# A change to a kernel

A Trainium2 kernel in Tile. Each change is traced through the code before it is run; then its result is given, and at the end why.

## The inputs

From the reference program:

~~~python
D_MODEL = 2048
BATCH = 1
SEQ = 256
DEPTH = 1
HEAD_DIM = 64
N_MIX_HEADS = D_MODEL // HEAD_DIM
A_HEADS = 3 * N_MIX_HEADS // 8
B_GROUPS = N_MIX_HEADS // 4
C_HEADS = N_MIX_HEADS - A_HEADS - B_GROUPS
A_WIDTH = A_HEADS * HEAD_DIM
B_WIDTH = B_GROUPS * HEAD_DIM
C_WIDTH = C_HEADS * HEAD_DIM
D_MIX = A_WIDTH + B_WIDTH + C_WIDTH
DILATED_PATTERNS = ((128, 1), (512, 4), (2048, 16))
BLOCK = 128
REL_BUCKETS = 32
REL_MAX_DISTANCE = 2048
CHUNK = 128
W_LORA = 64
A_LORA = 64
G_LORA = 256
C_LORA = W_LORA + A_LORA + G_LORA
C_IN_COLS = 3 * C_WIDTH + C_LORA
RWKV_GN_EPS = 64e-5
MEM_TOKENS = 256
MEM_HEADS = 4
MEM_HEAD_DIM = 128
MEM_INNER = MEM_HEADS * MEM_HEAD_DIM
D_FF = 5632
CONV_WIDTH = 3
IN_COLS = 3 * A_WIDTH + 2 * B_WIDTH + C_IN_COLS
NORM_EPS = 1e-6
NEG_INF = -1e30
kernel_name = 'hybrid_dilated_sgu_rwkv7_block'
_drawn_inputs = setup_inputs
def setup_inputs(seed: int = 0) -> dict:
    key = jax.random.key(seed)
    keys = jax.random.split(key, 40)
    counter = [0]
    def nxt():
        kk = keys[counter[0]]
        counter[0] += 1
        return kk
    def nrm(shape, scale=1.0):
        return scale * jax.random.normal(nxt(), shape, jnp.float32)
    def gain(shape):
        return 1.0 + nrm(shape, 0.1)
    L = DEPTH
    return {
        'x': nrm((BATCH, SEQ, D_MODEL)),
        'mem': nrm((BATCH, MEM_TOKENS, D_MODEL)),
        'rel_bias_table': nrm((REL_BUCKETS, A_HEADS), 0.5),
        'sandwich_gains': gain((L, 6, D_MODEL)),
        'mem_src_gain': gain((L, D_MODEL)),
        'w_in': nrm((L, D_MODEL, IN_COLS), D_MODEL ** -0.5),
        'w_out': nrm((L, D_MIX, D_MODEL), D_MIX ** -0.5),
        'attn_out_gain': gain((L, A_WIDTH)),
        'sgu_norm_gain': gain((L, B_WIDTH)),
        'sgu_w': nrm((L, B_GROUPS, CHUNK, CHUNK), CHUNK ** -0.5),
        'sgu_b': gain((L, B_GROUPS, CHUNK)),
        'sgu_out_gain': gain((L, B_WIDTH)),
        'rwkv_mu': jax.random.uniform(nxt(), (L, C_IN_COLS), jnp.float32),
        'rwkv_w0': nrm((L, C_WIDTH), 0.5),
        'rwkv_w_up': nrm((L, W_LORA, C_WIDTH), W_LORA ** -0.5),
        'rwkv_a0': nrm((L, C_WIDTH), 0.1),
        'rwkv_a_up': nrm((L, A_LORA, C_WIDTH), A_LORA ** -0.5),
        'rwkv_g_up': nrm((L, G_LORA, C_WIDTH), G_LORA ** -0.5),
        'rwkv_k_k': gain((L, C_WIDTH)),
        'rwkv_k_a': gain((L, C_WIDTH)),
        'rwkv_r_k': nrm((L, C_HEADS, HEAD_DIM), 0.1),
        'rwkv_ln_gain': gain((L, C_WIDTH)),
        'rwkv_ln_bias': nrm((L, C_WIDTH), 0.01),
        'mem_wq': nrm((L, D_MODEL, MEM_INNER), D_MODEL ** -0.5),
        'mem_wkv': nrm((L, D_MODEL, 2 * MEM_INNER), D_MODEL ** -0.5),
        'mem_wo': nrm((L, MEM_INNER, D_MODEL), MEM_INNER ** -0.5),
        'ffn_w_up': nrm((L, D_MODEL, 2 * D_FF), D_MODEL ** -0.5),
        'ffn_conv_w': nrm((L, CONV_WIDTH, 2 * D_FF), CONV_WIDTH ** -0.5),
        'ffn_conv_b': nrm((L, 2 * D_FF), 0.01),
        'ffn_w_down': nrm((L, D_FF, D_MODEL), D_FF ** -0.5),
    }
def setup_inputs(seed=0):
    import zlib
    import numpy as np
    out = dict(_drawn_inputs(seed))
    spreads = {}
    factors = {'rwkv_a0': 3.41, 'rwkv_k_k': 8.0, 'rwkv_ln_bias': 8.0, 'ffn_conv_b': 7.985}
    for name, (base, spread) in spreads.items():
        noise = np.random.default_rng([zlib.crc32(name.encode()), seed]).standard_normal(out[name].shape)
        drawn = base * np.exp(spread * noise) if base else spread * noise
        out[name] = jnp.asarray(drawn.astype(out[name].dtype))
    for name, factor in factors.items():
        out[name] = (out[name] * factor).astype(out[name].dtype)
    return out
~~~

## The kernel

This version passes the check below. Parts that the changes do not touch are left out, as marked.

~~~python
import math
from contextlib import ExitStack
import numpy as np
import concourse.bacc as bacc
import concourse.bass as bass
import concourse.tile as tile
from concourse import mybir
from concourse.bass_utils import run_bass_kernel_spmd
from concourse.masks import make_identity
F32 = mybir.dt.float32
F32R = mybir.dt.float32r
U32 = mybir.dt.uint32
AF = mybir.ActivationFunctionType
ALU = mybir.AluOpType
AX = mybir.AxisListType
PSUM = bass.MemoryType.PSUM
P = 128
D = 2048
S = 256
KT = D // P
A_HEADS = 12
A_W = 768
B_W = 512
C_W = 768
COL_Q, COL_K, COL_V = 0, 768, 1536
COL_BU, COL_BG = 2304, 2816
COL_C = 3328
COL_CR, COL_CK, COL_CV = COL_C, COL_C + 768, COL_C + 1536
COL_LO = COL_C + 2304
D_FF = 5632
FT = D_FF // P
KAPPA = math.exp(-0.5)
NEG = -1e30
REL_BUCKETS = 32
REL_MAX_DISTANCE = 2048
# ... lines 36 to 53 left out
    def __init__(self, per):
        self.per = per
        self.hi = []
        self.lo = []
    def h(self, k):
        return self.hi[k // self.per][:, k % self.per, :]
    def l(self, k):
        return self.lo[k // self.per][:, k % self.per, :]
class Concat:
    def __init__(self, parts):
        self.parts = parts
    def _at(self, k):
        for x, n in self.parts:
            if k < n:
                return x, k
            k -= n
    def h(self, k):
        x, i = self._at(k)
        return x.h(i)
    def l(self, k):
        x, i = self._at(k)
        return x.l(i)
AHEAD = 1500
RAW = 1024
RAW_BUFS = 4
UNIT = 2.6
SUBST = 3.0
TAIL = 3
PEC = 0.15
PE_ENGINE = mybir.EngineType.PE
WAIT = object()
class Lanes:
    def __init__(self, tc):
        self.tc = tc
        self.lanes = []
        self.t = 0.0
        self.last = None
    def add(self, gen):
        self.lanes.append([gen, self.t])
# ... lines 93 to 111 left out
    def advance(self, dt):
        self.t += dt
        for lane in list(self.lanes):
            while lane in self.lanes and lane[1] <= self.t and self.step(lane):
                pass
    def drain(self, until):
        while not until():
            n = 0
            for lane in sorted(self.lanes, key=lambda x: x[1])[:]:
                n += self.step(lane)
                if until():
                    return
            assert n or until(), ("lanes are stuck", [(l[0].gi_frame.f_lineno, l[0].gi_yieldfrom.gi_frame.f_lineno if l[0].gi_yieldfrom else 0) for l in self.lanes])
def hybrid_block(tc, a, out, dbg=None):
    nc = tc.nc
    dbg = dbg or {}
    with ExitStack() as ctx:
        cp = ctx.enter_context(tc.tile_pool(name="cp", bufs=1))
        wp = ctx.enter_context(tc.tile_pool(name="wp", bufs=1))
        hp = ctx.enter_context(tc.tile_pool(name="hp", bufs=1))
        dp = ctx.enter_context(tc.tile_pool(name="dp", bufs=1, space=bass.MemoryType.DRAM))
        pp = ctx.enter_context(tc.tile_pool(name="pp", bufs=1, space=PSUM))
        L = Lanes(tc)
        uid = [0]
        def nm(s):
            uid[0] += 1
            return f"{s}_{uid[0]}"
        def mk(pool, tag, bufs, shape=(P, 512), dt=F32):
            t = pool.tile(list(shape), dt, tag=tag, bufs=bufs, name=nm(tag))
            return t
        def view(t_, **kw):
            keys = " ".join(kw)
            return t_.rearrange(f"p ({keys}) -> p {keys}", **kw)
        def mmps():
            return mk(pp, "mm", 4)
        def auxp():
            return mk(pp, "auxp", 2)
        def auxq():
            return mk(pp, "auxq", 2)
        def small(n, tag="small", bufs=16):
            return mk(cp, tag, bufs, (P, 16))[:, :n]
        def dump(key, ap):
            if key in dbg:
                nc.sync.dma_start(dbg[key], ap)
        early = {}
        def raw_load(src, k0, nk, c0, nco, ahead=AHEAD):
            if (k0, nk, c0, nco) in early:
                return early.pop((k0, nk, c0, nco))
            raw = mk(wp, "raw", RAW_BUFS, (P, RAW))
            rv = raw[:, :nk * nco].rearrange("p (k c) -> p k c", k=nk)
            with tc.high_priority(offset=ahead):
                nc.sync.dma_start(rv, src[k0 * P:(k0 + nk) * P, c0:c0 + nco]
                                  .rearrange("(k p) c -> p k c", p=P))
            return rv
        def split(rv, nk, nco):
            hi = mk(wp, "hi", 3, (P, 1024), F32R)
            lo = mk(wp, "lo", 3, (P, 1024), F32R)
            hv = hi[:, :nk * nco].rearrange("p (k c) -> p k c", k=nk)
            lv = lo[:, :nk * nco].rearrange("p (k c) -> p k c", k=nk)
            with tc.high_priority(offset=AHEAD):
                nc.scalar.copy(hv, rv)
                with tc.issue_after(gcopy.ins):
                    nc.vector.tensor_tensor(lv, rv, hv.bitcast(F32), op=ALU.subtract)
            return hv, lv
        def units(src, kts, c0, nco):
            per_raw = RAW // nco
            per = 1024 // nco
            i = 0
            while i < len(kts):
# ... lines 181 to 188 left out
                i += n
        def wstat(src, c0, nco, X, kts=None):
            kts = kts or list(range(KT))
            nt = nco // P
# ... lines 193 to 207 left out
            return [p[:, :S] for p in ps]
        def xstat(src, kts, c0, nco, X, ps, first=True, last=True, tail=1):
            nk = len(kts)
            hold = []
# ... lines 212 to 232 left out
        def rstd_of(ss, n, mean, eps):
            t = small(n)
            nc.vector.tensor_scalar(t, ss, mean, eps, op0=ALU.mult, op1=ALU.add)
            return rsqrt(t, n)
        def rsqrt(t, n):
            r = small(n)
            last_pow[0] = nc.gpsimd.tensor_tensor(r, t, mhalf[:, :n], op=ALU.pow)
            return r
        def first_sums(part):
            s = small(1, "fs", 4)
            nc.vector.tensor_reduce(s, part[:, :3], axis=AX.X, op=ALU.add)
            nc.vector.tensor_scalar(s, s, 1.0 / D, 1e-6, op0=ALU.mult, op1=ALU.add)
            return s
        def row_rstd(part, s):
            t = small(1)
            nc.vector.scalar_tensor_tensor(t, part[:, 3:4], 1.0 / D, s, op0=ALU.mult, op1=ALU.add)
            return rsqrt(t, 1)
        def bcast_row(vec, new, eng=None):
            ts = []
            for c in range(vec.shape[0] // 512):
                t = new()
                (eng or nc.gpsimd).dma_start(t, vec[c * 512:(c + 1) * 512].partition_broadcast(P))
                ts.append(t)
            return ts
        def put_hi_lo(hi, lo, ps, scale=None):
            if scale is None:
                r = nc.scalar.copy(hi, ps)
                nc.vector.tensor_tensor(lo, ps, hi.bitcast(F32), op=ALU.subtract)
            else:
                r = nc.scalar.activation(hi, ps, AF.Copy, scale=scale)
                nc.vector.scalar_tensor_tensor(lo, ps, scale, hi.bitcast(F32), op0=ALU.mult,
                                               op1=ALU.subtract)
            return r
        def transposed(X, src, gcol, new):
            for j in range(KT // 2):
# ... lines 268 to 280 left out
                yield 1.5
        def row_factors(src, tmp, pins=(None,) * 4):
            r = mk(cp, "rs", 3, (P, 2))
            part = mk(cp, "rpart", 2, (P, 8))
# ... lines 285 to 294 left out
        def over_rows(r):
            ps = auxp()
            for t in range(2):
                nc.tensor.matmul(ps[:, t * P:(t + 1) * P], lhsT=r[:, t:t + 1].to_broadcast([P, P]), rhs=ident,
                                 start=True, stop=True)
            row = mk(cp, "rrow", 1, (P, S))
            nc.vector.tensor_copy(row, ps[:, :S])
            return row
        def load_rows(src, new, eng, second=None):
            r = [[], []]
            for c in range(4):
                if second and c == 1:
                    second()
                for t in range(2):
                    g = new()
                    eng.dma_start(g, src[t * P:(t + 1) * P, c * 512:(c + 1) * 512])
                    r[t].append(g)
            return r
        def hbuf():
            return mk(hp, "h", 16, dt=F32R)
        def hbuf32():
            return mk(hp, "h", 16)
# ... lines 317 to 319 left out
        sp = start.enter_context(tc.tile_pool(name="sp", bufs=1))
        grow = sp.tile([4 * KT, P], F32, name="grow")
# ... lines 322 to 324 left out
            def first_weights():
                early[0, 8, COL_LO, P] = raw_load(a["w_in"][0], 0, 8, COL_LO, P, 0)
            xt = load_rows(x2d, lambda: mk(sp, "x", 8), nc.sync, first_weights)
        mhalf = cp.tile([P, 24], F32, name="mhalf")
        nc.vector.memset(mhalf, -0.5)
        nc.scalar.activation(small(1), mhalf[:, :1], AF.Square)
        with tc.high_priority(offset=4 * AHEAD):
            ident = cp.tile([P, P], F32, name="ident")
            make_identity(nc, ident)
            gpar = cp.tile([P, 4 * KT], F32, name="gpar")
# ... lines 335 to 337 left out
        def gcol(n):
            return lambda k: gpar[:, n * KT + k:n * KT + k + 1]
# ... lines 340 to 346 left out
        blk = cp.tile([P, P], F32, name="blk")
# ... lines 348 to 350 left out
        cmask = cp.tile([P, 2, P], F32, name="cmask")
# ... lines 352 to 357 left out
        center = cp.tile([P, P], F32, name="center")
        nc.vector.scalar_tensor_tensor(center, blk, -1.0 / 64, ident, op0=ALU.mult, op1=ALU.add)
        NPR = 69
        prow = sp.tile([P, P], F32, name="prow")
# ... lines 362 to 372 left out
        par = cp.tile([P, NPR], F32, name="par")
        ps = auxp()
        nc.tensor.transpose(ps[:, :NPR], prow[:NPR, :], ident[:NPR, :NPR])
        nc.vector.tensor_copy(par, ps[:, :NPR])
        omu = cp.tile([P, 21], F32, name="omu")
        nc.vector.tensor_scalar(omu, par[:, 0:21], -1.0, 1.0, op0=ALU.mult, op1=ALU.add)
        oka = cp.tile([P, 6], F32, name="oka")
        nc.vector.tensor_scalar(oka, par[:, off["k_a"]:off["k_a"] + 6], -1.0, 1.0, op0=ALU.mult, op1=ALU.add)
        def pcol(key, i):
            return par[:, off[key] + i:off[key] + i + 1]
        tab = sp.tile([REL_BUCKETS, A_HEADS], F32, name="tab")
        nc.sync.dma_start(tab, a["rel_bias_table"])
        oneh = sp.tile([REL_BUCKETS, 384], F32, name="oneh")
        nc.sync.dma_start(oneh, a["c_onehot"])
        lnc = sp.tile([A_HEADS, 384], F32, name="lnc")
        nc.sync.dma_start(lnc, a["c_lncount"])
        ps = auxp()
        nc.tensor.matmul(ps[:A_HEADS, :384], lhsT=tab, rhs=oneh, start=True, stop=True)
        nc.vector.tensor_tensor(lnc, ps[:A_HEADS, :384], lnc, op=ALU.add)
        toep = dp.tile([A_HEADS, 384], F32, name="toep")
        nc.gpsimd.dma_start(toep, lnc)
        NF = 2 * FT
        cw = cp.tile([P, 4, NF], F32, name="cw")
        crow = sp.tile([P, 4, P], F32, name="crow")
        nc.sync.dma_start(crow[:NF, 0:3, :], a["ffn_conv_w"][0].rearrange("j (n p) -> n j p", p=P))
        nc.sync.dma_start(crow[:NF, 3, :], a["ffn_conv_b"][0].rearrange("(n p) -> n p", p=P))
        ps = auxp()
# ... lines 400 to 405 left out
        mp = mixer.enter_context(tc.tile_pool(name="mp", bufs=1))
        rstack = ExitStack()
        rp = rstack.enter_context(tc.tile_pool(name="rp", bufs=1))
        BN = rp.tile([P, 24, P], F32, name="BN")
        BR = rp.tile([P, 24, P], F32, name="BR")
# ... lines 411 to 414 left out
        def colt():
            return mk(mp, "col", 8)
        def et():
            return mk(rp, "et", 4)
        room = {"col": 8, "v": 3}
        def take(tag, n=1):
            L.drain(lambda: room[tag] >= n)
            room[tag] -= n
        def give(tag, n=1):
            room[tag] += n
        def ca():
            return mk(rp, "ca", 6)
        def nat():
            return mk(rp, "nat", 6)
        def s1():
            return mk(rp, "s1", 8, (P, 256))
        def k4():
            return mk(rp, "k4", 2, (P, 1024))
        def big():
            t = mk(rp, "ze", 1, (P, 3072))
            with tc.issue_after(first_pow.ins):
                nc.gpsimd.memset(t, 0.0)
            return t
        def vt():
            return mk(mp, "v", 3, (P, 516))
        def oct_():
            return mk(mp, "oc", 6, (P, 516))
        def ocr():
            return view(mk(mp, "oc", 6, (P, 516), F32R)[:, :512], k=2, t=S)
        def shifted(ps, dst, col):
            z = mk(mp, "z", 2, (P, S))
            nc.vector.tensor_tensor(z, ps, xrow, op=ALU.mult)
            nc.scalar.activation(dst, z, AF.Copy, scale=omu[:, col:col + 1])
            nc.vector.scalar_tensor_tensor(dst[:, 1:], z[:, :S - 1], par[:, col:col + 1], dst[:, 1:],
                                           op0=ALU.mult, op1=ALU.add)
        zl = rp.tile([P, S], F32, name="zl")
        zg = rp.tile([P, 2, S], F32, name="zg")
        lg = rp.tile([P, C_W], F32, name="lg")
# ... lines 453 to 459 left out
        def masked(dst, ps, w):
            n = dst.shape[1]
            nc.vector.copy_predicated(dst, msk[:, w:w + 1, :].to_broadcast([P, n, P]), view(ps, n=n, t=P))
        def decays():
            sgs, As = [], []
            for i in range(3):
# ... lines 466 to 469 left out
                A = ca()
# ... lines 471 to 485 left out
            for i in range(3):
                E = oct_()
# ... lines 488 to 501 left out
        def scores(ops, new):
            ps = [new(), new()]
            for n, (l, r, t0) in enumerate(ops):
                for e in range(2):
                    pr = slice(64 * e, 64 * e + 64)
                    nc.tensor.matmul(ps[e][:, n * P:(n + 1) * P], lhsT=l[pr, t0:t0 + P],
                                     rhs=r[pr, t0:t0 + P], start=True, stop=True)
            return ps
        def keys(i):
# ... lines 511 to 513 left out
            K = got["K", i]
# ... lines 515 to 531 left out
            F = et()
# ... lines 533 to 542 left out
            KK = ca()
# ... lines 544 to 557 left out
        def copy2(b, dst, src):
            if b % 2:
                nc.vector.tensor_copy(dst, src)
            else:
                nc.scalar.copy(dst, src)
        def inverse():
# ... lines 564 to 571 left out
            X = k4()
            nc.vector.transpose(X, Dg)
            T = k4()
            nc.scalar.copy(T, X)
            nc.gpsimd.memset(T[:, 0:1024:33], 1.0)
            ZE = big()
            ZE = view(ZE, l=24, t=P)
# ... lines 579 to 610 left out
            for g0 in (0, 3):
                G = {g: ZE[:, g * 4:g * 4 + 4, :] for g in range(g0, g0 + 3)}
# ... lines 613 to 630 left out
        def values(i):
# ... lines 632 to 634 left out
            K, R, KK = got["K", i], got["R", i], got["KK", i]
# ... lines 636 to 663 left out
            V = got["V", i]
# ... lines 665 to 679 left out
            nc.gpsimd.tensor_tensor(view(bt, c=2, d=256), view(bt, c=2, d=256),
                                    lb[:, None, :].to_broadcast([P, 2, 256]), op=ALU.add)
            yield 2.5
            give("v")
            got["prep", i] = (K, A, KK, R, Vn, bt, fac)
        ocT = Packed(2)
        for i in range(3):
            ocT.hi.append(None)
            ocT.lo.append(None)
        def state(i):
            while ("prep", i) not in got or "KM" not in got:
                yield WAIT
            K, A, KK, R, Vn, bt, fac = got["prep", i]
            KM = got["KM"][:, i]
            gu = ca()
            gu3 = view(gu, k=2, c=256)
            nc.gpsimd.dma_start(gu3, a["rwkv_g_up"][0][:, i * 256:(i + 1) * 256]
                                .rearrange("(k p) c -> p k c", p=P))
            hv, lv = ocr(), ocr()
            ocT.hi[i] = hv
            ocT.lo[i] = lv
            S0 = None
            for c in range(2):
                hc = i * 8 + c * 4
                ps = scores([(K, rh, q * S + c * P) for q in range(2) for rh in (KK, R)], auxq)
                for e in range(2):
                    nc.vector.copy_predicated(KM[:, e::2].rearrange("p h w t -> p h (w t)"),
                                              msk.rearrange("p w t -> p (w t)")[:, None, :]
                                              .to_broadcast([P, 2, 256]), view(ps[e], h=2, x=256))
                if c == 0:
                    KBn = et()
                    ps = auxq()
                    for q, src in ((0, K), (1, A)):
                        for t in range(2):
                            nc.tensor.transpose(ps[:, q * 256 + t * P:q * 256 + (t + 1) * P],
                                                src[:, t * S:t * S + P], ident)
                    nc.scalar.copy(KBn, ps)
                else:
                    give("col")
                yield 2.2
                ps = auxq()
                for q in range(2):
                    if c:
                        nc.tensor.matmul(ps[:, q * P:(q + 1) * P], lhsT=KK[:, q * S + P:q * S + S],
                                         rhs=S0[:, q * P:(q + 1) * P], start=True, stop=False)
                    for h in (2 * q, 2 * q + 1):
                        nc.tensor.matmul(ps[:, h * 64:(h + 1) * 64], lhsT=KM[:, h, 0, :],
                                         rhs=Vn[:, c * 256 + h * 64:c * 256 + (h + 1) * 64],
                                         start=(c == 0), stop=(c == 0 or h % 2 == 1))
                Rr = s1()
                nc.scalar.copy(Rr, ps[:, :256])
                yield 1.0
# ... lines 732 to 737 left out
                U = s1()
                nc.scalar.copy(U, ps[:, :256])
                yield 1.0
                S0n = None
                if c == 0:
                    ps = auxq()
                    for t in range(2):
                        o = ps[:, t * P:(t + 1) * P]
                        nc.tensor.matmul(o, lhsT=KBn[:, t * P:(t + 1) * P], rhs=Vn[:, t * P:(t + 1) * P],
                                         start=True, stop=False)
                        nc.tensor.matmul(o, lhsT=KBn[:, 256 + t * P:256 + (t + 1) * P],
                                         rhs=U[:, t * P:(t + 1) * P], start=False, stop=True)
                    S0n = s1()
                    for t in range(2):
                        nc.vector.scalar_tensor_tensor(S0n[:, t * P:(t + 1) * P], ps[:, t * P:(t + 1) * P],
                                                       fac[:, t:t + 1], blk, op0=ALU.mult, op1=ALU.mult)
                py = auxp()
                for q in range(2):
                    if c:
                        nc.tensor.matmul(py[:, q * P:(q + 1) * P], lhsT=R[:, q * S + P:q * S + S],
                                         rhs=S0[:, q * P:(q + 1) * P], start=True, stop=False)
                    for h in (2 * q, 2 * q + 1):
                        o = py[:, h * 64:(h + 1) * 64]
                        nc.tensor.matmul(o, lhsT=KM[:, h, 1, :],
                                         rhs=Vn[:, c * 256 + h * 64:c * 256 + (h + 1) * 64],
                                         start=(c == 0), stop=False)
                        nc.tensor.matmul(o, lhsT=BR[:, hc + h, :], rhs=U[:, h * 64:(h + 1) * 64],
                                         start=False, stop=(c == 0 or h % 2 == 1))
                S0 = S0n
                L.add(outputs(i, c, py, bt, gu3, hv, lv))
                if c:
                    give("col")
                yield 0.5
        def outputs(i, c, py, bt, gu3, hv, lv):
            yc = s1()
            var = small(4, "smq", 8)
            for h in range(4):
                s = slice(h * 64, (h + 1) * 64)
                nc.scalar.activation(yc[:, s], py[:, s], AF.Square, accum_out=var[:, h:h + 1])
            nc.vector.tensor_scalar(var, var, 1.0 / 64, 64e-5, op0=ALU.mult, op1=ALU.add)
            rs = small(4, "smq", 8)
            nc.gpsimd.tensor_tensor(rs, var, mhalf[:, :4], op=ALU.pow)
            for h in range(4):
                s = slice(h * 64, (h + 1) * 64)
                nc.vector.scalar_tensor_tensor(yc[:, s], py[:, s], rs[:, h:h + 1],
                                               lg[:, i * 256 + h * 64:i * 256 + (h + 1) * 64],
# ... lines 784 to 786 left out
            while "zg" not in got:
                yield WAIT
            pg = auxp()
            for k in range(2):
                nc.tensor.matmul(pg[:, :256], lhsT=zg[:, k, c * P:(c + 1) * P], rhs=gu3[:, k, :],
                                 start=(k == 0), stop=(k == 1))
            nc.vector.tensor_tensor(yc, yc, pg[:, :256], op=ALU.mult)
            yield 2.0
            ps = auxp()
            for t in range(2):
                nc.tensor.transpose(ps[:, t * P:(t + 1) * P], yc[:, t * P:(t + 1) * P], ident)
            pv = ps[:, :256].rearrange("p (k t) -> p k t", k=2)
            cs = slice(c * P, (c + 1) * P)
            put_hi_lo(hv[:, :, cs], lv[:, :, cs], pv)
            got["oc", i, c] = True
        def chain(*gens):
            for g in gens:
                yield from g
        ps = wstat(w_in, COL_LO, P, hT)
# ... lines 806 to 809 left out
        for i in range(3):
            L.add(state(i))
        for key, col, mucol, new in (("K", COL_CK, 6, colt), ("R", COL_CR, 0, colt),
                                     ("V", COL_CV, 12, lambda: vt()[:, :512])):
            for i in range(3):
                take("v" if key == "V" else "col")
                g = new()
                ps = wstat(w_in, col + i * 256, 2 * P, hT)
                gv = view(g, k=2, t=S)
                for t in range(2):
                    shifted(ps[t], gv[:, t, :], mucol + 2 * i + t)
                got[key, i] = g
        ps = wstat(w_in, COL_LO + P, 2 * P, hT)
        for t in range(2):
            shifted(ps[t], zg[:, t, :], 19 + t)
        nc.scalar.activation(zg, zg, AF.Sigmoid)
        got["zg"] = True
        take("v", 2)
        vA = [vt(), vt()]
        pv_ = [mmps(), mmps()]
        xstat(w_in, list(range(KT)), COL_V, 512, hT, pv_)
        for t in range(2):
            nc.scalar.activation(vA[t][:, :512], pv_[t], AF.Copy, scale=rx[:, t:t + 1])
        take("v")
        vB = vt()
        pv_ = [mmps(), mmps()]
        xstat(w_in, list(range(KT)), COL_V + 512, 256, hT, pv_)
        for t in range(2):
            nc.scalar.activation(vB[:, t * 256:(t + 1) * 256], pv_[t][:, :256], AF.Copy, scale=rx[:, t:t + 1])
        def vhead(b, h):
            if h < 8:
                return vA[b][:, h * 64:(h + 1) * 64]
            return vB[:, b * 256 + (h - 8) * 64:b * 256 + (h - 7) * 64]
        oaT = Packed(2)
        obT = Packed(2)
        def attention():
            asq = small(6, "asq", 1)
            oas = []
            b12 = view(mk(rp, "ze", 1, (P, 3072)), h=A_HEADS, x=256)
            base = toep[0:1, 0:1]
            nc.gpsimd.dma_start(b12, bass.AP(tensor=base.tensor, offset=base.offset,
                                             ap=[[1, P], [384, A_HEADS], [1, 256]]))
            yield 3.0
            for j in range(3):
                while ("k", j) not in got:
                    yield WAIT
                qT, kT = got["q", j], got["k", j]
                po = auxq()
                ov = view(po, b=2, h=4, d=64)
                den = small(8, "den", 2)
                bt = b12[:, 4 * j:4 * j + 4, :]
                for e0 in (0, 2):
                    c0 = (e0 // 2) * S
                    pss, scs, pts = [auxp(), auxp()], [], []
                    for q0, k1 in ((0, P), (P, S)):
                        for e in range(2):
                            pr = slice(64 * e, 64 * e + 64)
                            nc.tensor.matmul(pss[e][:, q0:q0 + k1], lhsT=qT[pr, c0 + q0:c0 + q0 + P],
                                             rhs=kT[pr, c0:c0 + k1], start=True, stop=True)
                    nmx = small(4)
                    for e in range(2):
                        sc = et()
                        nc.vector.tensor_tensor(sc[:, 0:128], pss[e][:, 0:128], bt[:, e0 + e, 128:256], op=ALU.add)
                        nc.vector.tensor_tensor(sc[:, 128:384], pss[e][:, 128:384], bt[:, e0 + e, :], op=ALU.add)
                        nc.vector.tensor_reduce(nmx[:, 2 * e:2 * e + 1], sc[:, 0:128], axis=AX.X, op=ALU.max,
                                                negate=True)
                        nc.vector.tensor_reduce(nmx[:, 2 * e + 1:2 * e + 2], sc[:, 128:384], axis=AX.X,
                                                op=ALU.max, negate=True)
                        nc.scalar.activation(sc[:, 0:128], sc[:, 0:128], AF.Exp, bias=nmx[:, 2 * e:2 * e + 1],
                                             accum_out=den[:, e0 + e:e0 + e + 1])
                        nc.scalar.activation(sc[:, 128:384], sc[:, 128:384], AF.Exp,
                                             bias=nmx[:, 2 * e + 1:2 * e + 2],
                                             accum_out=den[:, 4 + e0 + e:5 + e0 + e])
                        scs.append(sc)
                    yield 4.5
                    for sc in scs:
                        pt = auxp()
                        for b in range(3):
                            nc.tensor.transpose(pt[:, b * P:(b + 1) * P], sc[:, b * P:(b + 1) * P], ident)
                        pT = et()
                        nc.vector.tensor_copy(pT[:, :384], pt[:, :384])
                        pts.append(pT)
                    yield 2.0
                    for e in range(e0, e0 + 2):
                        h, pT = 4 * j + e, pts[e - e0]
                        nc.tensor.matmul(ov[:, 0, e, :], lhsT=pT[:, 0:P], rhs=vhead(0, h),
                                         start=True, stop=True)
                        nc.tensor.matmul(ov[:, 1, e, :], lhsT=pT[:, P:2 * P], rhs=vhead(0, h),
                                         start=True, stop=False)
                        nc.tensor.matmul(ov[:, 1, e, :], lhsT=pT[:, 2 * P:3 * P], rhs=vhead(1, h),
                                         start=False, stop=True)
                give("col", 2)
                rden = small(8)
                nc.vector.reciprocal(rden, den)
                oa = ca()
                nc.vector.tensor_tensor(view(oa, q=8, d=64), view(po, q=8, d=64),
                                        rden.unsqueeze(2).to_broadcast([P, 8, 64]), op=ALU.mult)
                for b in range(2):
                    junk = et()
                    nc.scalar.activation(junk[:, :256], oa[:, b * 256:(b + 1) * 256], AF.Square,
                                         accum_out=asq[:, b * 3 + j:b * 3 + j + 1])
                oas.append(oa)
                yield 2.0
            atot = small(2)
            nc.vector.tensor_reduce(atot, asq.rearrange("p (b j) -> p b j", b=2), axis=AX.X, op=ALU.add)
            ars = rstd_of(atot, 2, 1.0 / A_W, 1e-6)
            for oa in oas:
                for b in range(2):
                    o = oa[:, b * 256:(b + 1) * 256]
                    nc.vector.tensor_scalar(o, o, ars[:, b:b + 1], None, op0=ALU.mult)
            yield 2.5
            for j in range(3):
                ps = auxp()
                pv = view(ps, k=2, t=S)
                for b in range(2):
                    for k in range(2):
                        nc.tensor.transpose(pv[:, k, b * P:(b + 1) * P],
                                            oas[j][:, b * 256 + k * P:b * 256 + (k + 1) * P], ident)
                hv = view(hbuf(), k=2, t=S)
                lv = view(hbuf(), k=2, t=S)
                for k in range(2):
                    bi = [z[:, k, :].rearrange("p (b i) -> p b i", b=2) for z in (hv, lv, pv)]
                    put_hi_lo(bi[0], bi[1], bi[2][:, :, ::-1], scale=pcol("ag", 2 * j + k))
                oaT.hi.append(hv)
                oaT.lo.append(lv)
                yield 2.0
            got["oa"] = True
        def gating():
            WT = []
            wsrc = a["sgu_w"][0].rearrange("g i j -> i g j")
            for q in range(2):
                wn = nat()
                nc.gpsimd.dma_start(view(wn, g=4, j=P), wsrc[:, q * 4:(q + 1) * 4, :])
                nc.gpsimd.affine_select(view(wn, g=4, j=P), view(wn, g=4, j=P), pattern=[[0, 4], [-1, P]],
                                        compare_op=ALU.is_ge, fill=0.0, base=0, channel_multiplier=1)
                yield 4.0
                ps = auxq()
                for g in range(4):
                    nc.tensor.transpose(ps[:, g * P:(g + 1) * P], wn[:, g * P:(g + 1) * P], ident)
                wt = nat()
                nc.scalar.copy(wt, ps)
                WT.append(view(wt, g=4, i=P))
                yield 2.0
            sgain = ca()
            nc.gpsimd.dma_start(sgain, a["sgu_norm_gain"][0].partition_broadcast(P))
            while "Bg" not in got:
                yield WAIT
            gl = got["Bg"]
            for t in range(2):
                g = gl[t]
                st = small(6)
                nc.vector.bn_stats(st, g)
                mv = small(2)
                nc.vector.bn_aggr(mv, st)
                rs = rstd_of(mv[:, 1:2], 1, 1.0, 1e-6)
                nc.vector.tensor_scalar(g, g, mv[:, 0:1], rs, op0=ALU.subtract, op1=ALU.mult)
                nc.vector.tensor_tensor(g, g, sgain, op=ALU.mult)
                yield 4.0
            pms = []
            for t in range(2):
                pm = auxq()
                for g in range(8):
                    nc.tensor.matmul(pm[:, g * 64:(g + 1) * 64], lhsT=WT[g // 4][:, g % 4, :],
                                     rhs=gl[t][:, g * 64:(g + 1) * 64], start=True, stop=True)
                mx_ = et()
                nc.vector.tensor_tensor(view(mx_, g=8, d=64), view(pm, g=8, d=64),
                                        par[:, off["sb"]:off["sb"] + 8].unsqueeze(2).to_broadcast([P, 8, 64]),
                                        op=ALU.add)
                pms.append(mx_)
# ... lines 979 to 981 left out
            for t in range(2):
                mx_ = pms[t]
                nc.vector.tensor_tensor(mx_, mx_, got["Bu"][t], op=ALU.mult)
                bsq = small(1)
                junk = et()
                nc.scalar.activation(junk, mx_, AF.Square, accum_out=bsq)
                rs = rstd_of(bsq, 1, 1.0 / B_W, 1e-6)
                nc.vector.tensor_scalar(mx_, mx_, rs, None, op0=ALU.mult)
                yield 3.5
            while "w_in" not in got:
                yield WAIT
            for j in range(2):
                ps = auxq()
                pv = view(ps, k=2, t=S)
                for t in range(2):
                    for k in range(2):
                        nc.tensor.transpose(pv[:, k, t * P:(t + 1) * P],
                                            pms[t][:, (2 * j + k) * P:(2 * j + k + 1) * P], ident)
                hv = view(hbuf(), k=2, t=S)
                lv = view(hbuf(), k=2, t=S)
                for k in range(2):
                    put_hi_lo(hv[:, k, :], lv[:, k, :], pv[:, k, :], scale=pcol("sg", 2 * j + k))
                obT.hi.append(hv)
                obT.lo.append(lv)
                yield 2.0
            got["ob"] = True
# ... lines 1008 to 1021 left out
        def gate(key, col):
            L.drain(lambda: "KM" in got)
            z2 = k4()
            pz = [mmps(), mmps()]
            xstat(w_in, list(range(KT)), col, 512, hT, pz)
            z = []
            for t in range(2):
                g = z2[:, t * 512:(t + 1) * 512]
                nc.scalar.activation(g, pz[t], AF.Gelu_apprx_tanh, scale=rx[:, t:t + 1])
                z.append(g)
            got[key] = z
        def state_done():
            return all(("oc", i, 1) in got for i in range(3))
        def after_state(gen):
            while not state_done():
                yield WAIT
            yield from gen
# ... lines 1039 to 1048 left out
        def memory(mrows):
            got["rm"] = rm = row_factors(mrows, xtmp)
            yield 5.0
            got["mrow"] = over_rows(rm)
            yield from transposed(mT, mrows, gcol(3), lambda: mk(xp, "mT", 16, dt=F32R))
        def mix_out(take):
# ... lines 1055 to 1057 left out
            for c in range(2):
                ps = [mmps(), mmps()]
                xstat(w_out, [10, 11, 12, 13, 14, 15], c * 512, 512, oT, ps, last=False)
                pss.append(ps)
            L.drain(lambda: "oa" in got)
            for c in range(2):
                xstat(w_out, [0, 1, 2, 3, 4, 5], c * 512, 512, oT, pss[c], first=False, last=False)
            L.drain(lambda: "ob" in got)
            rstack.close()
            res = right.enter_context(tc.tile_pool(name="res", bufs=1, side="right"))
            xp = right2.enter_context(tc.tile_pool(name="xp", bufs=1, side="right"))
            mrows = load_rows(a["mem"][0], lambda: mk(res, "row", 8), nc.gpsimd)
            gb1 = bcast_row(gains[1], lambda: mk(xp, "gb", 8))
            L.add(memory(mrows))
            for c in range(2):
                xstat(w_out, [6, 7, 8, 9], c * 512, 512, oT, pss[c], first=False)
                take(c, pss[c])
            for c in range(2, 4):
                ps = [mmps(), mmps()]
                xstat(w_out, list(range(16)), c * 512, 512, oT, ps, tail=TAIL if c == 3 else 1)
                take(c, ps)
            L.drain(lambda: not L.lanes)
        def post_norm(ps_of, gbf, xinf, ygn, tmp):
            part = [small(4, "part", 4), small(4, "part", 4)]
            yg = [[None] * 4, [None] * 4]
            s3 = [None, None]
            def take(c, ps):
                if c == 3:
                    with tc.high_priority(offset=2 * AHEAD):
                        return take_(c, ps)
                take_(c, ps)
            def take_(c, ps):
                for t in range(2):
                    nc.scalar.activation(tmp(), ps[t], AF.Square, accum_out=part[t][:, c:c + 1])
                    y = ygn()
                    nc.vector.tensor_tensor(y, ps[t], gbf()[c], op=ALU.mult)
                    yg[t][c] = y
                    if c == 2:
                        s3[t] = first_sums(part[t])
# ... lines 1097 to 1101 left out
        def finish(part, s3, yg, xin):
            rs = [row_rstd(part[t], s3[t]) for t in range(2)]
            for t in range(2):
                for c in range(4):
                    if c == 3:
                        nc.scalar.activation(yg[t][c], yg[t][c], AF.Copy, scale=rs[t])
                        nc.gpsimd.tensor_tensor(yg[t][c], yg[t][c], xin[t][c], op=ALU.add)
                    else:
                        nc.vector.scalar_tensor_tensor(yg[t][c], yg[t][c], rs[t], xin[t][c], op0=ALU.mult,
                                                       op1=ALU.add)
# ... lines 1112 to 1115 left out
        def xtmp():
            return mk(xp, "tmp", 4)
# ... lines 1118 to 1191 left out
        def att_out(take):
            for c in range(4):
                ps = [mmps(), mmps()]
                xstat(wo, list(range(4)), c * 512, 512, xoT, ps, tail=TAIL if c == 3 else 1)
                take(c, ps)
# ... lines 1197 to 1209 left out
        fp = ffn.enter_context(tc.tile_pool(name="fp", bufs=1))
        w_up = a["ffn_w_up"][0]
        w_dn = a["ffn_w_down"][0]
        def conv(ps, dst, n):
            z = mk(fp, "z", 4, (P, S))
            nc.vector.tensor_tensor(z, ps, x2row, op=ALU.mult)
            nc.scalar.activation(dst, z, AF.Identity, bias=cw[:, 3, n:n + 1], scale=cw[:, 2, n:n + 1])
            nc.vector.scalar_tensor_tensor(dst[:, 1:], z[:, :S - 1], cw[:, 1, n:n + 1], dst[:, 1:],
                                           op0=ALU.mult, op1=ALU.add)
            nc.vector.scalar_tensor_tensor(dst[:, 2:], z[:, :S - 2], cw[:, 0, n:n + 1], dst[:, 2:],
                                           op0=ALU.mult, op1=ALU.add)
# ... lines 1221 to 1239 left out
        def down(take):
            for c in range(4):
                ps = [mmps(), mmps()]
                xstat(w_dn, list(range(FT)), c * 512, 512, hid, ps, tail=TAIL if c == 3 else 1)
                take(c, ps)
# ... lines 1245 to 1250 left out
_INS = ("x", "mem", "rel_bias_table", "sandwich_gains", "mem_src_gain", "w_in", "w_out", "attn_out_gain",
# ... lines 1252 to 1254 left out
def kernel(**inputs):
    arrays = {k: np.ascontiguousarray(inputs[k]) for k in _INS}
    arrays["c_onehot"], arrays["c_lncount"] = rel_constants()
    nc = bacc.Bacc("TRN2", target_bir_lowering=False, num_devices=1)
    aps = {k: nc.dram_tensor(f"in_{k}_dram", v.shape, mybir.dt.from_np(v.dtype), kind="ExternalInput").ap()
           for k, v in arrays.items()}
    out = nc.dram_tensor("out_0_dram", arrays["x"].shape, F32, kind="ExternalOutput").ap()
    with tile.TileContext(nc) as tc:
        hybrid_block(tc, aps, out)
    feeds = {f"in_{k}_dram": v for k, v in arrays.items()}
    r = run_bass_kernel_spmd(nc, [feeds], core_ids=[0])
    return r.results[0]["out_0_dram"]
~~~

## The check

Each version is built for the chip and then run in the instruction-level simulator with its race detector on. The run must end, and the outputs must be finite and agree with the reference within bounds. A version can fail by a data race, a semaphore race, a deadlock, NaN or inf, wrong values, a read of memory that it has not written, or a refusal by the build. The simulator fills memory that was never written with NaN and refuses most reads of bytes that still belong to an earlier tile. Tile gives a tile its slot at its first write; tiles of one tag take their slots in the order in which the code first writes them, while other ready work may be reordered; a deadlock over slots is found when the kernel is built.

## Change 1, to the kernel above

~~~diff
--- before.py
+++ after.py
@@ -843,8 +843,8 @@
         oaT = Packed(2)
         obT = Packed(2)
         def attention():
-            asq = small(6, "asq", 1)
             oas = []
+            asq = None
             b12 = view(mk(rp, "ze", 1, (P, 3072)), h=A_HEADS, x=256)
             base = toep[0:1, 0:1]
             nc.gpsimd.dma_start(b12, bass.AP(tensor=base.tensor, offset=base.offset,
@@ -855,8 +855,6 @@
                     yield WAIT
                 qT, kT = got["q", j], got["k", j]
                 po = auxq()
-                ov = view(po, b=2, h=4, d=64)
-                den = small(8, "den", 2)
                 bt = b12[:, 4 * j:4 * j + 4, :]
                 for e0 in (0, 2):
                     c0 = (e0 // 2) * S
@@ -867,6 +865,7 @@
                             nc.tensor.matmul(pss[e][:, q0:q0 + k1], lhsT=qT[pr, c0 + q0:c0 + q0 + P],
                                              rhs=kT[pr, c0:c0 + k1], start=True, stop=True)
                     nmx = small(4)
+                    den = small(4, "den", 2)
                     for e in range(2):
                         sc = et()
                         nc.vector.tensor_tensor(sc[:, 0:128], pss[e][:, 0:128], bt[:, e0 + e, 128:256], op=ALU.add)
@@ -876,12 +875,18 @@
                         nc.vector.tensor_reduce(nmx[:, 2 * e + 1:2 * e + 2], sc[:, 128:384], axis=AX.X,
                                                 op=ALU.max, negate=True)
                         nc.scalar.activation(sc[:, 0:128], sc[:, 0:128], AF.Exp, bias=nmx[:, 2 * e:2 * e + 1],
-                                             accum_out=den[:, e0 + e:e0 + e + 1])
+                                             accum_out=den[:, 2 * e:2 * e + 1])
                         nc.scalar.activation(sc[:, 128:384], sc[:, 128:384], AF.Exp,
                                              bias=nmx[:, 2 * e + 1:2 * e + 2],
-                                             accum_out=den[:, 4 + e0 + e:5 + e0 + e])
+                                             accum_out=den[:, 2 * e + 1:2 * e + 2])
                         scs.append(sc)
-                    yield 4.5
+                    rden = small(4)
+                    nc.vector.reciprocal(rden, den)
+                    for e, sc in enumerate(scs):
+                        for b, w in ((0, slice(0, 128)), (1, slice(128, 384))):
+                            nc.vector.tensor_scalar(sc[:, w], sc[:, w], rden[:, 2 * e + b:2 * e + b + 1],
+                                                    None, op0=ALU.mult)
+                    yield 5.0
                     for sc in scs:
                         pt = auxp()
                         for b in range(3):
@@ -890,49 +895,51 @@
                         nc.vector.tensor_copy(pT[:, :384], pt[:, :384])
                         pts.append(pT)
                     yield 2.0
-                    for e in range(e0, e0 + 2):
-                        h, pT = 4 * j + e, pts[e - e0]
-                        nc.tensor.matmul(ov[:, 0, e, :], lhsT=pT[:, 0:P], rhs=vhead(0, h),
-                                         start=True, stop=True)
-                        nc.tensor.matmul(ov[:, 1, e, :], lhsT=pT[:, P:2 * P], rhs=vhead(0, h),
-                                         start=True, stop=False)
-                        nc.tensor.matmul(ov[:, 1, e, :], lhsT=pT[:, 2 * P:3 * P], rhs=vhead(1, h),
-                                         start=False, stop=True)
+                    for b, w in ((0, slice(0, S)), (1, slice(P, S))):
+                        for e in range(2):
+                            nc.tensor.matmul(po[64 * e:64 * e + 64, c0 + w.start:c0 + w.stop],
+                                             lhsT=vhead(b, 4 * j + e0 + e),
+                                             rhs=pts[e][:, b * S:b * S + w.stop - w.start],
+                                             start=(b == 0), stop=(b == 1))
                 give("col", 2)
-                rden = small(8)
-                nc.vector.reciprocal(rden, den)
                 oa = ca()
-                nc.vector.tensor_tensor(view(oa, q=8, d=64), view(po, q=8, d=64),
-                                        rden.unsqueeze(2).to_broadcast([P, 8, 64]), op=ALU.mult)
-                for b in range(2):
-                    junk = et()
-                    nc.scalar.activation(junk[:, :256], oa[:, b * 256:(b + 1) * 256], AF.Square,
-                                         accum_out=asq[:, b * 3 + j:b * 3 + j + 1])
+                nc.vector.tensor_copy(oa, po)
+                sq = et()
+                nc.scalar.activation(sq, po, AF.Square)
+                if asq is None:
+                    asq = s1()
+                    nc.gpsimd.tensor_tensor(asq, sq[:, :S], sq[:, S:], op=ALU.add)
+                else:
+                    for k in range(2):
+                        nc.gpsimd.tensor_tensor(asq, asq, sq[:, k * S:(k + 1) * S], op=ALU.add)
                 oas.append(oa)
-                yield 2.0
+                yield 3.0
+            ps = auxp()
+            for b in range(2):
+                nc.tensor.matmul(ps[:, b:b + 1], lhsT=asq[:, b * P:(b + 1) * P], rhs=cmask[:, 1, P - 1:P],
+                                 start=True, stop=True)
             atot = small(2)
-            nc.vector.tensor_reduce(atot, asq.rearrange("p (b j) -> p b j", b=2), axis=AX.X, op=ALU.add)
+            nc.vector.tensor_copy(atot, ps[:, :2])
             ars = rstd_of(atot, 2, 1.0 / A_W, 1e-6)
-            for oa in oas:
-                for b in range(2):
-                    o = oa[:, b * 256:(b + 1) * 256]
-                    nc.vector.tensor_scalar(o, o, ars[:, b:b + 1], None, op0=ALU.mult)
-            yield 2.5
-            for j in range(3):
-                ps = auxp()
-                pv = view(ps, k=2, t=S)
-                for b in range(2):
-                    for k in range(2):
-                        nc.tensor.transpose(pv[:, k, b * P:(b + 1) * P],
-                                            oas[j][:, b * 256 + k * P:b * 256 + (k + 1) * P], ident)
+            yield 1.5
+            ps = auxp()
+            for b in range(2):
+                nc.tensor.matmul(ps[:, b * P:(b + 1) * P], lhsT=ars[:, b:b + 1].to_broadcast([P, P]), rhs=ident,
+                                 start=True, stop=True)
+            row = s1()
+            nc.vector.tensor_copy(row, ps[:, :S])
+            for j, oa in enumerate(oas):
+                ov = view(oa, k=2, t=S)
+                (nc.gpsimd if j == 2 else nc.vector).tensor_tensor(
+                    ov, ov, row[:, None, :].to_broadcast([P, 2, S]), op=ALU.mult)
                 hv = view(hbuf(), k=2, t=S)
                 lv = view(hbuf(), k=2, t=S)
                 for k in range(2):
-                    bi = [z[:, k, :].rearrange("p (b i) -> p b i", b=2) for z in (hv, lv, pv)]
+                    bi = [z[:, k, :].rearrange("p (b i) -> p b i", b=2) for z in (hv, lv, ov)]
                     put_hi_lo(bi[0], bi[1], bi[2][:, :, ::-1], scale=pcol("ag", 2 * j + k))
                 oaT.hi.append(hv)
                 oaT.lo.append(lv)
-                yield 2.0
+            yield 2.0
             got["oa"] = True
         def gating():
             WT = []
~~~

### Trace

1. The diff, hunk by hunk.
   - `asq = small(6, "asq", 1)` becomes `asq = None`, so tag "asq" goes.
   - `ov` (a view of `po`) and the 8-wide `den` go. `den = small(4, "den", 2)` is now made per head pair.
   - `accum_out` columns become 2e and 2e+1. `rden` and four in-place `tensor_scalar` on `sc` are added, and the yield goes from 4.5 to 5.0.
   - The value matmuls now put head dims on partitions: `po[64e:64e+64, c0+...]`, with `lhsT=vhead(...)`.
   - The tail is `oa` as a plain copy, `sq` (tag "et"), `asq` as an "s1" tile, two N=1 matmuls against `cmask[:, 1, P-1:P]`, a row broadcast into "s1" `row`, and a multiply split over Vector and GpSimd. The final transposes go.

2. Softmax layout. Does each reciprocal reach the queries it belongs to? In `sc`, columns 0:128 are query block 0 and 128:384 are query block 1 over 256 keys. For e=0 the sums go to den columns 0 and 1; for e=1, to 2 and 3. All four columns of `den` are therefore written before `nc.vector.reciprocal(rden, den)`. The scaling takes `rden[:, 2 * e + b:...]` with slices 0:128 for b=0 and 128:384 for b=1. Query is the partition in both operands, so the scale is per partition, as a `[P, 1]` pointer scalar on Vector allows. All 384 columns of `sc` were written.

3. Value matmul, run by hand for j=0, e0=0, c0=0. The transposes give pT[:, 0:128] = keys 0 × queries 0, pT[:, 128:256] = keys 0 × queries 1, and pT[:, 256:384] = keys 1 × queries 1.
   - b=0, w=0:256: rhs is columns 0:256, lhsT is `vhead(0, 0+e)` [128, 64], and the output is [64, 256] at columns 0:256.
   - b=1, w=128:256: rhs is `[:, 256:384]`, output columns 128:256.
   That is the causal sum: query block 0 sees keys 0, and block 1 sees both.
   Middle trip j=1, e0=2: c0=256, heads 6 and 7, columns 256:512.
   Last trip j=2, e0=2: heads 10 and 11. `vhead` takes `vB[:, b*256+128:b*256+192]` and the next 64 columns, inside the 512 that were filled.

4. Written-bits. Do two interleaved groups in one bank spoil each other? The order is (b0,e0), (b0,e1), (b1,e0), (b1,e1). The Trainium skill's PSUM page says `first_mm` clears the bank only on the quadrants that the matmul writes. Here e=0 is partitions 0–63 (quadrants 0, 1) and e=1 is 64–127 (quadrants 2, 3). So (b0,e1) leaves e=0's bits set, and (b1,e0) adds on columns 128:256, which (b0,e0) set. At c0=256 a new start clears bits of columns 0:256 but keeps their data, and nothing more accumulates there. Columns c0:c0+128 never see `stop=True` themselves, only columns c0+128:c0+256 of the same partitions do; the stop flag has no observable effect on the hardware, which does not settle the simulator. All 512 columns on 128 partitions are written before they are read.

5. Operand legality of the half-height outputs. Contraction starts at partition 0 with 128 rows; output starts at 0 or 64 with 64 columns of the array. The TensorE page places column tiles at 0/32/64/96, set by the output's start partition. Both column tiles use the full row span, so no pair of different row tiles meets in one bank.

6. Channel order. Partition 64e+d and half k = e0/2 give channel 256j + 128k + 64e + d. `pcol("ag", 2 * j + k)` indexes 128-channel groups in that order, and the removed transposes produced the same [channel, (b i)] layout. The `[:, :, ::-1]` reversal still acts within each query block of `ov[:, k, :]`. The transposes are not missed.

7. Sum of squares. At j=0, asq = sq[:, :256] + sq[:, 256:]. At j=1 and j=2 both halves are added, giving six halves of 128 channels, 768 in all, which agrees with `1.0 / A_W`. GpSimd reads only `sq` and `asq`, both SBUF; PSUM `po` is read by Vector and ScalarE, and Tile orders those same-bank reads.

8. Is `cmask[:, 1, P-1:P]` a column of ones? Its fill is left out. `cmask` is in the persistent pool "cp". Index w=1 pairs with R in `scores`, whose output has keys on partitions and queries on columns; if `cmask` holds the same masks, an inclusive key ≤ query mask has its last column full, while w=0 (KK) would be strict. The index chosen fits, but the value 1.0 is not shown, so it remains a residual risk without a printed fault.

9. Row broadcast. The N=1 matmuls give out[query, b] = Σp asq[p, b·128+query]. `ars[:, b:b+1].to_broadcast([P, P])` against `ident` gives out[m, n] = ars[n, b], the construction in `over_rows`. `row` gets 256 columns, as `[P, 2, S]` broadcasting needs. Each two-matmul bank holds disjoint columns, with nothing accumulated after the second start.

10. Slots. Could the long-held `asq` starve "s1" (8 slots)? Its users are Rr, U, S0n and yc in state and outputs. Attention also writes "ze" (1 slot) through `b12`, and `after_state` exists for such ordering, but the line that adds attention is left out. Apart from that, `asq` and `row` use two slots, and a state lane drops Rr and U within its next segments, so no printed cycle is closed by them.
   "et" has 4: two `sc`, then each pT can take a slot after its `sc` is transposed; `sq` follows the matmuls that free pT. It replaces two `junk` tiles.
   `po` gets its slot at its first matmul, after the yields, and keeps it across the second pair's yields as before.
   At the end no PSUM tile waits on `hbuf()`: the removed transposes held an "auxp" there, the new reads are of SBUF `oa`.

11. Lifetime at the pool's close. `rstack.close()` follows `L.drain(lambda: "oa" in got)`, and `got["oa"]` is set after every use of `row`, `asq` and `oa`. Later use is only of `hv`, `lv` in pool "hp". Space: tag "asq" is removed and every tile fits an existing tag's size, so nothing grows.

12. Weighing. Layout, accumulation bits, operand placement and lifetimes agree. The riskiest new access is the interleaved accumulation into two partition halves of `po`, closed by `po[64 * e:64 * e + 64, ...]` putting the groups in different quadrants. The hidden fill of `cmask` and hidden lane order leave some doubt. The forecast is a pass.

Verdict before the run: it passes the check (chance of passing: 82 in 100).

### Result

The version passed the check. It also gave the right result on a Trainium2 chip.

## Why change 1 passed

A near version read memory that it had not written, or went out of bounds:

~~~text
RuntimeError: Attempt to read data for sbuf tensor den_529_3218 (id: 405) accessed memory that's partially uninitialized
~~~

From that version to this one:

~~~diff
--- before.py
+++ after.py
@@ -856,5 +856,4 @@
                 qT, kT = got["q", j], got["k", j]
                 po = auxq()
-                den = small(8, "den", 2)
                 bt = b12[:, 4 * j:4 * j + 4, :]
                 for e0 in (0, 2):
@@ -867,4 +866,5 @@
                                              rhs=kT[pr, c0:c0 + k1], start=True, stop=True)
                     nmx = small(4)
+                    den = small(4, "den", 2)
                     for e in range(2):
                         sc = et()
@@ -876,14 +876,14 @@
                                                 op=ALU.max, negate=True)
                         nc.scalar.activation(sc[:, 0:128], sc[:, 0:128], AF.Exp, bias=nmx[:, 2 * e:2 * e + 1],
-                                             accum_out=den[:, e0 + e:e0 + e + 1])
+                                             accum_out=den[:, 2 * e:2 * e + 1])
                         nc.scalar.activation(sc[:, 128:384], sc[:, 128:384], AF.Exp,
                                              bias=nmx[:, 2 * e + 1:2 * e + 2],
-                                             accum_out=den[:, 4 + e0 + e:5 + e0 + e])
+                                             accum_out=den[:, 2 * e + 1:2 * e + 2])
                         scs.append(sc)
-                    rden = small(8)
+                    rden = small(4)
                     nc.vector.reciprocal(rden, den)
                     for e, sc in enumerate(scs):
                         for b, w in ((0, slice(0, 128)), (1, slice(128, 384))):
-                            nc.vector.tensor_scalar(sc[:, w], sc[:, w], rden[:, 4 * b + e0 + e:4 * b + e0 + e + 1],
+                            nc.vector.tensor_scalar(sc[:, w], sc[:, w], rden[:, 2 * e + b:2 * e + b + 1],
                                                     None, op0=ALU.mult)
                     yield 5.0
~~~

The easiest place to break is the normaliser, moved ahead of the value matmuls. `nc.vector.reciprocal(rden, den)` now runs once per head pair and reads every column of `den`, so each must be written by then. `den = small(4, "den", 2)` is made inside the `e0` loop, and `accum_out=den[:, 2 * e:2 * e + 1]` and `den[:, 2 * e + 1:2 * e + 2]` fill columns 0, 1 for e=0 and 2, 3 for e=1: four of four.

The near version kept an 8-wide `den` per `j` with indices `e0 + e` and `4 + e0 + e`. On the pass e0=0 only columns 0, 1, 4 and 5 are written, while its reciprocal read all 8. Columns 2, 3, 6 and 7 were unwritten, which is the "partially uninitialized" read of `den_529_3218`. The rule comes from the check and the message: a read such as this reciprocal's must cover only written bytes.

The scaling there used only columns 0, 1, 4 and 5 on that pass, so the unwritten four did not reach `sc`; on a chip likely harmless, not run.

The earlier kernel also used those eight indices; there the reciprocal stood after the whole `e0` loop, when all 8 were written.

The trace in hindsight. Step 2 decided the case: it counted den columns 0 and 1 for e=0, 2 and 3 for e=1, all before the reciprocal, which is exactly what the near version lacked. Step 4 closed the accumulation risk by quadrants, and the right chip result agrees with it. Step 8 rested on the left-out fill of `cmask`; the correct values settle that its last column served as ones. Step 10 rested partly on left-out lines of `state` and on the hidden adding of the attention lane; the finished build and run settle that no slot deadlock arises in this order.

To carry over. When a whole-tile read such as a reciprocal is moved into a loop that fills the tile in parts, count the columns written by the first trip against the columns read; shrinking the tile to one trip's share must go with new indices in both writer and reader.
